# A change to a kernel

A Trainium2 kernel in raw Bass. Each change is traced through the code before it is run; then its result is given, and at the end why.

## The inputs

From the reference program:

~~~python
D_MODEL = 1024
BATCH = 1
SEQ = 512
DEPTH = 2
NORM_EPS = 1e-6
D_FF = 2816
FFN_RES_SCALE = 0.5
REL_BUCKETS = 32
REL_MAX_DIST = 128
GDN_HEADS = 4
GDN_DK = 128
GDN_DV = 128
GDN_CONV = 4
GDN_CHUNK = 64
NSA_HEADS = 8
NSA_GROUPS = 2
NSA_DK = 96
NSA_DV = 64
CMP_LEN = 32
CMP_STRIDE = 16
CMP_HIDDEN = 256
SEL_LEN = 64
SEL_TOPK = 16
WINDOW = 512
Q_BLOCK = 128
GLA_HEADS = 4
GLA_DK = 64
GLA_DV = 128
GLA_RANK = 16
GLA_TAU = 16
GLA_CHUNK = 16
N_BRANCH = 3
MASK_VALUE = -1e30
D_IN = sum(width for _, width in IN_COLUMNS)
kernel_name = "hybrid_gdn_nsa_gla_macaron"
~~~

The reference program's inputs, by name, type and shape:

~~~text
x: float32 [1, 512, 1024]
rel_bias: float32 [32, 8]
ffn1_norm_pre: float32 [2, 1024]
ffn1_w_gate_up: float32 [2, 1024, 5632]
ffn1_w_down: float32 [2, 2816, 1024]
ffn1_norm_post: float32 [2, 1024]
mix_norm_pre: float32 [2, 1024]
w_in: float32 [2, 1024, 8432]
gdn_conv_w: float32 [2, 4, 1536]
gdn_a_log: float32 [2, 4]
gdn_dt_bias: float32 [2, 4]
gdn_norm_w: float32 [2, 128]
nsa_pe_k: float32 [2, 32, 96]
nsa_cmp_k_w1: float32 [2, 3072, 256]
nsa_cmp_k_w2: float32 [2, 256, 96]
nsa_pe_v: float32 [2, 32, 64]
nsa_cmp_v_w1: float32 [2, 2048, 256]
nsa_cmp_v_w2: float32 [2, 256, 64]
gla_gate_w: float32 [2, 16, 256]
gla_gate_b: float32 [2, 256]
gla_norm_w: float32 [2, 128]
w_branch_gdn: float32 [2, 512, 1024]
w_branch_nsa: float32 [2, 512, 1024]
w_branch_gla: float32 [2, 512, 1024]
w_out: float32 [2, 1024, 1024]
mix_norm_post: float32 [2, 1024]
ffn2_norm_pre: float32 [2, 1024]
ffn2_w_gate_up: float32 [2, 1024, 5632]
ffn2_w_down: float32 [2, 2816, 1024]
ffn2_norm_post: float32 [2, 1024]
~~~

## The kernel

This version passes the check below. Parts that the changes do not touch are left out, as marked.

~~~python
from contextlib import ExitStack
import concourse.bass as bass
from concourse import mybir
F32 = mybir.dt.float32
F32R = mybir.dt.float32r
ALU = mybir.AluOpType
ACT = mybir.ActivationFunctionType
AX = mybir.AxisListType.X
P = 128
D = 1024
S = 512
DEPTH = 2
FF = 2816
NT = S // P
KD = D // P
# ... lines 16 to 18 left out
GDN_H = 4
GDN_C = 64
NSA_H = 8
# ... lines 22 to 25 left out
NCMP = 31
CMP_LEN = 32
CMP_STRIDE = 16
# ... lines 29 to 37 left out
RLEN = 1024
WLEN = RLEN - P
PARAM_COLS = {}
_at = 0
for _name, _n in (("ffn1_pre", KD), ("mix_pre", KD), ("ffn2_pre", KD), ("conv", 48), ("gdn_norm", 1),
# ... lines 43 to 55 left out
def sbuf(nc, name, shape, dtype):
    return nc.sbuf_tensor(f"{name}_{nc.next_id()}", shape, dtype)
def phase(nc, names):
    return {n: nc.alloc_semaphore(name=f"{n}_{nc.next_id()}") for n in names}
def retire(nc, sems):
    nums = sorted(s.num for s in sems.values())
    first = nums[0]
    for a, b in zip(nums, nums[1:] + [None]):
        if b != a + 1:
            nc.sync.sem_clear(range(first, a + 1))
            first = b
# ... lines 67 to 69 left out
def load(nc, out, in_):
    s = phase(nc, ["load"])
# ... lines 72 to 83 left out
    e.matmul(out, w_hi, m_hi, start=start, stop=False, skip_group_check=True)
    e.matmul(out, w_lo, m_hi, start=False, stop=False, skip_group_check=True)
    return e.matmul(out, w_hi, m_lo, start=False, stop=stop, skip_group_check=True)
HALF = 4
STREAM = []
FIRST_JOB = {}
def _stream():
    column = lambda kind, n: [(kind, n, i) for i in range(2)]
    gate = lambda b, chunk: [("gate", (b, chunk), i) for i in range(2)]
    merge = lambda b, chunk: gate(b, chunk) + [("branch", (b, chunk), 0)]
    heads = [j for half in range(4) for j in
             [x for c in range(3) for x in column("gla", 3 * half + c)] + merge(0, half)]
    for name, jobs in (("gdn_prepare", [x for c in range(3) for x in gate(2, c)]),
                       ("gdn", [x for n in range(NSA_CHUNKS) for x in column("nsa", n)]),
                       ("gdn_out", gate(2, 3)),
                       ("compress", [x for c in range(4, KD) for x in merge(0, c)]),
                       ("heads", heads),
                       ("gla_prepare", [x for c in range(4, KD) for x in gate(2, c)]),
                       ("gla", [x for c in range(KD) for x in merge(1, c)]),
                       ("last", [("branch", (2, c), 0) for c in range(KD)])):
        FIRST_JOB[name] = len(STREAM)
        STREAM.extend(jobs)
_stream()
# ... lines 107 to 118 stand in the diff
        for job in jobs:
            self.sum_of.append(n)
            n += job[5]
        self.branches = [n for n, x in enumerate(sums) if x[0] == "branch"]
        self.stores = [n for n, x in enumerate(sums) if x[0] in ("store", "tanh")]
    def width(self, j):
        return HALF * (self.jobs[j][0] if j < self.n else P)
    def load(self, e, j):
        w = self.width(j)
        if j - 1 - self.split > 0:
            e.wait_ge(self.s["b_lo"], j - 1 - self.split)
        e.dma_start(self.raw[:, j % 2, 0:w], self.src(j)[:, 0:w]).then_inc(self.s[f"b_raw{j % 2}"], 16)
    def loads(self, e):
        for j in range(self.loaded, self.n + 2):
            self.load(e, j)
        self.loads_done(e)
    def loads_done(self, e):
        slot = (self.n + 1) % 2
        if n := (self.n + 1) // 2 + 1 - self.loaded // 2:
            e.wait_ge(self.s[f"b_raw{slot}"], 16 * n)
    def hi(self, e, j):
        n = self.width(j)
        if j >= self.loaded:
            e.wait_ge(self.s[f"b_raw{j % 2}"], 16 * (j // 2 + 1 - self.loaded // 2))
        if j >= 2:
            e.wait_ge(self.s["b_acc"], j - 1)
        e.copy(self.hi_[:, j % 2, 0:n], self.raw[:, j % 2, 0:n]).then_inc(self.s["b_hi"], 1)
    def lo(self, e, j):
        n = self.width(j)
        e.wait_ge(self.s["b_hi"], j + 1 - self.split)
        e.tensor_tensor(self.lo_[:, j % 2, 0:n], self.raw[:, j % 2, 0:n], self.hi_[:, j % 2, 0:n].bitcast(F32),
                        ALU.subtract).then_inc(self.s["b_lo"], 1)
    def bank(self, n):
        return self.banks[n % len(self.banks)]
    def mm(self, e, j, part=None):
        w, m_hi, m_lo, k0, first, last = self.jobs[j]
        if j >= self.split and part != 1:
            e.wait_ge(self.s["b_lo"], j + 1 - self.split)
        m = self.sum_of[j]
        if first and m >= len(self.banks) and part != 1:
            self._read(e, m - len(self.banks))
        for k in range(HALF // 2 if part == 1 else 0, HALF // 2 if part == 0 else HALF):
            ins = mm3(e, self.bank(m)[0:w, :], self.hi_[:, j % 2, k * w:(k + 1) * w], self.lo_[:, j % 2, k * w:(k + 1) * w],
                      m_hi[:, k0 + k, :], m_lo[:, k0 + k, :], first and k == 0, last and k == HALF - 1)
        if part != 0:
            ins.then_inc(self.s["b_acc"], 1)
# ... lines 165 to 171 left out
    def out(self, e, n):
        kind, dst = self.sums[n]
        if kind == "branch":
            return
        self._sum_ready(e, n)
        if kind == "gate":
            done = [b for b in self.branches if b < n]
            if done:
                e.wait_ge(self.s["b_pr"], len(done))
            e.activation(self.sg[:, :], self.bank(n)[:, :], ACT.Tanh, scale=0.5).then_inc(self.s["b_out"], 1)
        else:
            i = self.stores.index(n)
            if i >= 2:
                e.wait_ge(self.s[f"b_st{i % 2}"], 16 * (i // 2))
            w = dst.shape[0]
            if kind == "tanh":
                e.activation(self.stage[0:w, i % 2, :], self.bank(n)[0:w, :], ACT.Tanh, scale=0.5).then_inc(self.s["b_out"], 1)
            else:
                e.copy(self.stage[0:w, i % 2, :], self.bank(n)[0:w, :]).then_inc(self.s["b_out"], 1)
            self._read(e, n)
            e.dma_start(dst, self.stage[0:w, i % 2, :]).then_inc(self.s[f"b_st{i % 2}"], 16)
    def product(self, e, n):
        i = self.branches.index(n)
        first, chunk = self.sums[n][1]
# ... lines 196 to 198 left out
        if first:
            out = self.merged[:, bass.ds(chunk, 1), :].rearrange("p a n -> p (a n)")
        elif i:
# ... lines 202 to 204 left out
    def add(self, e, n):
        i = self.branches.index(n)
        first, chunk = self.sums[n][1]
        if first:
# ... lines 209 to 216 left out
def column_jobs(w, h_hi, h_lo):
    return [(w, h_hi, h_lo, i * HALF, i == 0, i == 1) for i in range(2)]
def merge_jobs(h_hi, h_lo, o_hi, o_lo, chunk, first):
    jobs = column_jobs(P, h_hi, h_lo) + [(P, o_hi, o_lo, 0, True, True)]
    return jobs, [("gate", None), ("branch", (first, chunk))]
def norm_transpose(nc, C, w_pre, h_hi, h_lo, raw, first):
    s = phase(nc, ["xn0", "xn1", "tr", "hi", "first0", "first1"])
    x, ps, rstd = C["x"], C["ps"], C["rstd"]
    with ExitStack() as ctx:
        xn = ctx.enter_context(sbuf(nc, "nt_xn", [P, NT, D], F32))
        with nc.Block() as block:
            @block.sync
            def _(e):
                load_first(e, s, raw, first)
            @block.scalar
            def _(e):
                for t in range(NT):
                    for half in range(2):
                        e.wait_ge(s["tr"], 2 * t + half + 1)
                        for b in range(4):
                            k = 4 * half + b
                            ins = e.mul(h_hi[:, k, t * P:(t + 1) * P], ps[2 * t + half][:, b * P:(b + 1) * P], w_pre[:, k:k + 1])
# ... lines 239 to 244 left out
            def _(e):
                for t in range(0, NT, 2):
                    e.tensor_scalar(xn[:, t, :], x[:, t, :], rstd[:, t:t + 1], None, ALU.mult).then_inc(s["xn0"], 1)
                for t in range(NT):
                    for half in range(2):
                        e.wait_ge(s["hi"], 2 * t + half + 1)
                        for b in range(4):
                            k = 4 * half + b
                            e.scalar_tensor_tensor(out=h_lo[:, k, t * P:(t + 1) * P], in0=ps[2 * t + half][:, b * P:(b + 1) * P],
                                                   scalar=w_pre[:, k:k + 1], in1=h_hi[:, k, t * P:(t + 1) * P].bitcast(F32),
# ... lines 255 to 267 left out
def load_first(e, s, raw, first):
    for u in range(2):
        n = first[u].shape[-1]
        e.dma_start(raw[:, u, 0:n], first[u]).then_inc(s[f"first{u}"], 16)
    for u in range(2):
        e.wait_ge(s[f"first{u}"], 16)
def weight_buffers(nc, ctx):
    hi = ctx.enter_context(sbuf(nc, "w_hi", [P, 2, D], F32R))
    lo = ctx.enter_context(sbuf(nc, "w_lo", [P, 2, D], F32R))
    return hi, lo
def ffn_gate_up(nc, C, l, raw, w_gu, h_hi, h_lo, a_hi, a_lo, first):
    s = phase(nc, ["raw0", "raw1", "hi0", "hi1", "lo0", "lo1", "acc0", "acc1", "silu", "act", "ahi", "alo", "first0", "first1"])
    ps = C["ps"]
    with ExitStack() as ctx:
        hi, lo = weight_buffers(nc, ctx)
        sg = ctx.enter_context(sbuf(nc, "sg", [P, S], F32))
        a32 = ctx.enter_context(sbuf(nc, "a32", [P, S], F32))
        RAW, HI, LO, ACC = ([s[n + "0"], s[n + "1"]] for n in ("raw", "hi", "lo", "acc"))
        FREE = [s["silu"], s["act"]]
        with nc.Block() as block:
            @block.sync
            def _(e):
                for u in range(2):
                    e.sem_inc(RAW[u], 16)
                with e.Fori(1, KF) as it:
                    for u in range(2):
                        e.wait_ge(LO[u], it + 1)
                        e.dma_start(raw[:, u, :], w_gu[l, it, u]).then_inc(RAW[u], 16)
                for u in range(2):
                    e.wait_ge(LO[u], KF + 1)
                load_first(e, s, raw, first)
            @block.tensor
            def _(e):
                for u in range(2):
                    e.sem_inc(ACC[u], 1)
                with e.Fori(0, KF) as it:
                    for u in range(2):
# ... lines 305 to 307 left out
                        for k in range(KD):
                            ins = mm3(e, ps[u][:, :], hi[:, u, k * P:(k + 1) * P], lo[:, u, k * P:(k + 1) * P],
                                      h_hi[:, k, :], h_lo[:, k, :], k == 0, k == KD - 1)
                        ins.then_inc(ACC[u], 1)
            @block.scalar
            def _(e):
                def split_hi(it, u):
                    e.wait_ge(RAW[u], 16 * (it + 1))
                    e.wait_ge(ACC[u], it + 1)
                    e.copy(hi[:, u, :], raw[:, u, :]).then_inc(HI[u], 1)
                e.sem_inc(s["silu"], 1)
                def silu(it):
                    e.wait_ge(ACC[0], it + 2)
                    e.wait_ge(s["act"], it + 1)
                    e.activation(sg[:, :], ps[0][:, :], ACT.Silu).then_inc(s["silu"], 1)
# ... lines 323 to 327 left out
                with e.Fori(0, KF - 1) as it:
                    split_hi(it + 1, 0)
                    silu(it)
                    split_hi(it + 1, 1)
                    a_hi_copy(it)
                silu(KF - 1)
                a_hi_copy(KF - 1)
            @block.vector
            def _(e):
                for n in ("lo0", "lo1", "act", "alo"):
                    e.sem_inc(s[n], 1)
                def split_lo(it, u):
                    e.wait_ge(HI[u], it + 1)
                    e.tensor_tensor(lo[:, u, :], raw[:, u, :], hi[:, u, :].bitcast(F32), ALU.subtract).then_inc(LO[u], 1)
                def act(it):
                    e.wait_ge(ACC[1], it + 2)
                    e.wait_ge(s["silu"], it + 2)
# ... lines 345 to 359 left out
def contract(nc, C, l, raw, w_rows, kc, m_hi, m_lo, w_post, res):
    s = phase(nc, ["raw0", "raw1", "hi0", "hi1", "lo0", "lo1", "used0", "used1", "wp", "wpr", "y0", "y1", "tr", "sq", "ss",
                   "sqrt", "rstd", "t", "x0", "x1", "ssx", "rsx"])
    ps, x, rstd_x = C["ps"], C["x"], C["rstd"]
    pairs = kc // 2
    with ExitStack() as ctx:
        hi, lo = weight_buffers(nc, ctx)
# ... lines 367 to 373 left out
        RAW, HI, LO, USED = ([s[n + "0"], s[n + "1"]] for n in ("raw", "hi", "lo", "used"))
        with nc.Block() as block:
            @block.sync
            def _(e):
                for u in range(2):
                    e.sem_inc(RAW[u], 16)
                with e.Fori(1, pairs) as it:
                    for u in range(2):
                        e.wait_ge(LO[u], it + 1)
                        e.dma_start(raw[:, u, :], w_rows[l, it, u]).then_inc(RAW[u], 16)
# ... lines 384 to 390 left out
            def _(e):
                with e.Fori(0, pairs) as it:
                    for u in range(2):
                        e.wait_ge(RAW[u], 16 * (it + 1))
                        e.wait_ge(USED[u], it + 1)
                        e.copy(hi[:, u, :], raw[:, u, :]).then_inc(HI[u], 1)
# ... lines 397 to 400 left out
                def squares(t):
                    e.wait_ge(s["tr"], t + 1)
                    for half in range(2):
                        n = 2 * t + half
                        if n >= 2:
                            e.wait_ge(s["sq"], n - 1)
                        e.activation(junk[:, half, :], ps[n][:, :], ACT.Square, accum_out=ssq[:, t, half:half + 1]).then_inc(s["sq"], 1)
# ... lines 408 to 414 left out
                squares(0)
                for t in range(NT):
                    if t + 1 < NT:
                        squares(t + 1)
# ... lines 419 to 427 left out
            def _(e):
                e.sem_inc(LO[0], 1)
                e.sem_inc(LO[1], 1)
                with e.Fori(0, pairs) as it:
                    for u in range(2):
                        e.wait_ge(HI[u], it + 1)
                        e.tensor_tensor(lo[:, u, :], raw[:, u, :], hi[:, u, :].bitcast(F32), ALU.subtract).then_inc(LO[u], 1)
# ... lines 435 to 463 left out
            def _(e):
                e.sem_inc(USED[0], 1)
                e.sem_inc(USED[1], 1)
                def pair(it, first, last):
                    for u in range(2):
                        e.wait_ge(HI[u], it + 1)
                        e.wait_ge(LO[u], it + 2)
                        for c in range(KD):
                            ins = mm3(e, ps[c][:, :], hi[:, u, c * P:(c + 1) * P], lo[:, u, c * P:(c + 1) * P],
                                      m_hi[:, 2 * it + u, :], m_lo[:, 2 * it + u, :], first and u == 0, last and u == 1)
                        ins.then_inc(USED[u], 1)
                pair(0, True, False)
                with e.Fori(1, pairs - 1) as it:
                    pair(it, False, False)
                pair(pairs - 1, False, True)
                e.wait_ge(s["y0"], KD // 2)
                e.wait_ge(s["y1"], KD // 2)
                for t in range(NT):
                    for c in range(KD):
                        ins = e.transpose(ps[2 * t + c // 4][:, (c % 4) * P:(c % 4 + 1) * P], yT[:, c, t * P:(t + 1) * P], C["ident"])
                    ins.then_inc(s["tr"], 1)
    retire(nc, s)
def ffn(nc, C, l, w_pre, w_gu, w_down, w_post):
    with ExitStack() as outer:
        a_hi = outer.enter_context(sbuf(nc, "a_hi", [P, KF, S], F32R))
        a_lo = outer.enter_context(sbuf(nc, "a_lo", [P, KF, S], F32R))
        raw = raw_buffer(nc, outer)
        with ExitStack() as ctx:
            h_hi = ctx.enter_context(sbuf(nc, "h_hi", [P, KD, S], F32R))
            h_lo = ctx.enter_context(sbuf(nc, "h_lo", [P, KD, S], F32R))
# ... lines 494 to 501 stand in the diff
        RAW, HI, LO, ACC, FREE = ([s[n + "0"], s[n + "1"]] for n in ("raw", "hi", "lo", "acc", "free"))
        def over(e, n, body, first=0):
            if n - first == 1:
                body(first)
            elif n > first:
                with e.Fori(first, n) as it:
                    body(it)
        def starts():
            seen, out = [0, 0], []
            for iters, widths, _, _ in runs:
                out.append(tuple(seen))
                for u in range(len(widths)):
                    seen[u] += iters
            return out
        BASE = starts()
        with nc.Block() as block:
            @block.sync
            def _(e):
                for u in range(2):
                    e.sem_inc(RAW[u], 16)
                for run, ((iters, widths, src, _), base) in enumerate(zip(runs, BASE)):
                    def body(it):
                        for u, w in enumerate(widths):
# ... lines 525 to 530 stand in the diff
                    e.sem_inc(ACC[u], 1)
                for (iters, widths, _, _), base in zip(runs, BASE):
                    def body(it):
                        for u, w in enumerate(widths):
                            e.wait_ge(HI[u], it + (base[u] + 1))
                            e.wait_ge(LO[u], it + (base[u] + 2))
                            e.wait_ge(FREE[u], it + (base[u] + 1))
                            for k in range(KD):
                                ins = mm3(e, ps[u][0:w, :], hi[:, u, k * w:(k + 1) * w], lo[:, u, k * w:(k + 1) * w],
                                          h_hi[:, k, :], h_lo[:, k, :], k == 0, k == KD - 1)
                            ins.then_inc(ACC[u], 1)
                    over(e, iters, body)
            @block.scalar
            def _(e):
                e.sem_inc(FREE[0], 1)
                for (iters, widths, _, dst), base in zip(runs, BASE):
                    def split_hi(it, u):
                        n = KD * widths[u]
                        e.wait_ge(RAW[u], 16 * it + 16 * (base[u] + 1))
                        e.wait_ge(ACC[u], it + (base[u] + 1))
                        e.copy(hi[:, u, 0:n], raw[:, u, 0:n]).then_inc(HI[u], 1)
                    def out0(it):
                        e.wait_ge(ACC[0], it + (base[0] + 2))
                        e.copy(dst(it, 0), ps[0][0:widths[0], :]).then_inc(FREE[0], 1)
# ... lines 555 to 564 left out
            def _(e):
# ... lines 566 to 568 left out
                for (iters, widths, _, dst), base in zip(runs, BASE):
                    def split_lo(it, u):
                        n = KD * widths[u]
                        e.wait_ge(HI[u], it + (base[u] + 1))
                        e.tensor_tensor(lo[:, u, 0:n], raw[:, u, 0:n], hi[:, u, 0:n].bitcast(F32), ALU.subtract).then_inc(LO[u], 1)
# ... lines 574 to 587 left out
def merge_last(nc, C, l, w_stream, gla_gates, o_hi, o_lo, g_hi, g_lo, raw, first):
    s = phase(nc, Background.SEMS + ["tg0", "tg1", "ghi", "first0", "first1"])
    ps, merged = C["ps"], C["merged"]
    sums = [("branch", (False, c)) for c in range(KD)]
    bg = Background(C, s, w_stream, l, FIRST_JOB["last"], [(P, o_hi, o_lo, 0, True, True)] * KD, sums, [ps[0], ps[1]])
    with ExitStack() as ctx:
        tg = ctx.enter_context(sbuf(nc, "tanh_gate", [P, 2, KD // 2, S], F32))
        with nc.Block() as block:
            @block.sync
            def _(e):
# ... lines 598 to 601 left out
                load_first(e, s, raw, first)
            @block.gpsimd
            def _(e):
                bg.lo(e, 1)
                for c in range(KD):
                    if c + 2 <= bg.n:
                        bg.lo(e, c + 2)
                    bg.add(e, c)
            @block.tensor
            def _(e):
                for c in range(KD):
                    bg.mm(e, c)
# ... lines 614 to 643 left out
def gated_output(nc, C, o_raw, z, norm_w, o_hi, o_lo, stream, jobs, sums):
    s = phase(nc, Background.SEMS + ["sq", "ss", "ln", "rs", "silu", "a", "b", "hi"])
    ps = C["ps"]
    H = 4
    bg = Background(C, s, *stream, jobs, sums, [ps[4]])
    with ExitStack() as ctx:
# ... lines 650 to 652 left out
        with nc.Block() as block:
# ... lines 654 to 657 left out
            def _(e):
                for j in range(1, bg.n + 1):
                    bg.lo(e, j)
            @block.scalar
            def _(e):
                if jobs:
                    bg.hi(e, 1)
                e.activation(sz[:, :, :], z, ACT.Silu).then_inc(s["silu"], 1)
# ... lines 666 to 680 left out
            @block.tensor
            def _(e):
                if jobs:
                    bg.mm(e, 0)
                for h in range(H):
                    e.wait_ge(s["sq"], h + 1)
                    e.matmul(ps[h][:, :], C["ones"], sq[:, h, :], start=True, stop=True).then_inc(s["ss"], 1)
                if jobs:
                    bg.mm(e, 1)
            @block.vector
            def _(e):
                e.wait_ge(s["silu"], 1)
                for h in range(H):
                    e.wait_ge(s["rs"], h + 1)
                    e.scalar_tensor_tensor(out=rs[:, h, :], in0=o_raw[:, h, :], scalar=norm_w, in1=rs[:, h, :],
                                           op0=ALU.mult, op1=ALU.mult).then_inc(s["a"], 1)
                    e.wait_ge(s["a"], h + 1)
                    e.tensor_tensor(sz[:, h, :], sz[:, h, :], rs[:, h, :], ALU.mult).then_inc(s["b"], 1)
                for h in range(H):
                    e.wait_ge(s["hi"], h + 1)
                    e.tensor_tensor(o_lo[:, h, :], sz[:, h, :], o_hi[:, h, :].bitcast(F32), ALU.subtract)
    retire(nc, s)
def gdn_prepare(nc, C, prm, pT, miscT, qkv, ba, beta, g, stream, jobs, sums):
# ... lines 704 to 712 stand in the diff
        ny = ctx.enter_context(sbuf(nc, "sp_ny", [P, NT, 4], F32))
        ea = ctx.enter_context(sbuf(nc, "exp_a_log", [P, 4], F32))
        eb = ctx.enter_context(sbuf(nc, "exp_b", [P, NT, 4], F32))
        w = prm["conv"]
        with nc.Block() as block:
            @block.sync
            def _(e):
                bg.loads(e)
# ... lines 721 to 736 stand in the diff
                e.wait_ge(s["ba"], 1)
                e.tensor_tensor(y[:, :, :], ba[:, :, 4:8], prm["dt_bias"].unsqueeze(1).to_broadcast([P, NT, 4]), ALU.add).then_inc(s["y"], 1)
                e.wait_ge(s["y"], 1)
                e.tensor_scalar(ny[:, :, :], y[:, :, :], -1.0, None, ALU.mult).then_inc(s["ny"], 1)
                e.wait_ge(s["ny"], 1)
                e.tensor_tensor(ny[:, :, :], ny[:, :, :], y[:, :, :], ALU.min).then_inc(s["my"], 1)
                conv(0)
                conv(1)
                e.wait_ge(s["eb"], 1)
# ... lines 746 to 752 stand in the diff
                e.wait_ge(s["sp"], 1)
                e.wait_ge(s["ea"], 1)
                e.scalar_tensor_tensor(out=g[:, :, :], in0=y[:, :, :], scalar=-1.0, in1=ea[:, :].unsqueeze(1).to_broadcast([P, NT, 4]),
                                       op0=ALU.mult, op1=ALU.mult)
                for c in range(2 * GDN_H):
# ... lines 758 to 770 stand in the diff
                e.activation(ea[:, :], prm["a_log"], ACT.Exp).then_inc(s["ea"], 1)
                e.wait_ge(s["ba"], 1)
                e.activation(eb[:, :, :], ba[:, :, 0:4], ACT.Exp, scale=-1.0).then_inc(s["eb"], 1)
                e.wait_ge(s["my"], 1)
                e.activation(ny[:, :, :], ny[:, :, :], ACT.Exp).then_inc(s["ex"], 1)
                bg.hi(e, 0)
# ... lines 777 to 783 stand in the diff
                for c in range(4):
# ... lines 785 to 795 stand in the diff
            @block.gpsimd
            def _(e):
                bg.lo(e, 0)
                bg.lo(e, 1)
                for c in range(2 * GDN_H):
                    e.wait_ge(s["silu"], c + 1)
                    if c >= 4:
                        e.wait_ge(s["ss"], c - 3)
                    e.tensor_tensor(sq[:, c % 4, :], qkv[:, c, :], qkv[:, c, :], ALU.mult).then_inc(s["sq"], 1)
                    if c + 2 <= bg.n:
                        bg.lo(e, c + 2)
            @block.tensor
            def _(e):
                for t in range(NT):
                    ins = e.transpose(ps[7][:, t * P:t * P + 80], miscT[:, t * P:(t + 1) * P], C["ident"][0:80, 0:80])
                ins.then_inc(s["tr"], 1)
                def squares(c):
                    e.wait_ge(s["sq"], c + 1)
                    if c >= 4:
                        e.wait_ge(s["ln"], c - 3)
# ... lines 816 to 826 stand in the diff
                   "kk", "kq", "dtm", "at", "L0", "bbeta", "trk", "trv", "kde", "ken", "vb", "lv", "b1t", "T", "U", "q", "qs",
                   "uq", "wu", "u", "wt", "vs", "vn", "o", "st", "S", "os"] + Background.SEMS)
    ps = C["ps"]
    bg = Background(C, s, *stream, jobs, sums, [ps[6], ps[7]])
    H = GDN_H
    HB = lambda ap: ap.rearrange("p (h c) -> p h c", h=H)
    cols = bass.ts(t, P)
    (qt, kt, vt, gb, DT, DN, EG, L, AT, B, Tm, U, Q, u, wT, kd, vb, kbe, qd, vn, St, sm) = (
        W[n] for n in ("qt", "kt", "vt", "gb", "DT", "DN", "EG", "L", "AT", "B", "Tm", "U", "Q", "u", "wT", "kd", "vb",
                       "kbe", "qd", "vn", "St", "sm"))
    qkv, beta, g, o_raw = W["qkv"], W["beta"], W["g"], W["o_raw"]
    gc, ekd, egc, beg, bt, gt = (sm[:, i, :] for i in range(6))
    lvl = lambda n: C["lvl"][:, n * P:(n + 1) * P].unsqueeze(1).to_broadcast([P, H, P])
    bc = lambda ap: ap.unsqueeze(1).to_broadcast([P, H, P])
    NL = 6
    with nc.Block() as block:
        @block.sync
        def _(e):
            bg.loads(e)
        @block.gpsimd
        def _(e):
            bg.lo(e, 1)
            e.wait_ge(s["L0"], H)
            for n in range(NL):
                e.tensor_tensor(B[:, n, :, :], L[:, :, :], lvl(n), ALU.mult).then_inc(s["lv"], 1)
                bg.lo(e, n + 2)
            for j in range(NL + 2, bg.n + 1):
                bg.lo(e, j)
# ... lines 855 to 918 left out
        def _(e):
            e.copy(kt[:, :, :], qkv[:, H:2 * H, cols]).then_inc(s["kt"], 1)
            bg.hi(e, 1)
            e.copy(qt[:, :, :], qkv[:, 0:H, cols]).then_inc(s["qt"], 1)
            e.wait_ge(s["gcb"], 1)
            e.activation(EG[:, :, :], HB(ps[1][:, :]), ACT.Exp).then_inc(s["eg"], 1)
            e.copy(vt[:, :, :], qkv[:, 2 * H:3 * H, cols]).then_inc(s["vt"], 1)
# ... lines 926 to 947 left out
        def _(e):
            bg.mm(e, 0, 0)
# ... lines 950 to 956 left out
            bg.mm(e, 0, 1)
# ... lines 958 to 972 left out
            bg.mm(e, 1)
# ... lines 974 to 978 left out
            bg.mm(e, 2)
            for n in range(1, NL):
# ... lines 981 to 986 left out
                bg.mm(e, n + 2, 0)
# ... lines 988 to 997 left out
                bg.mm(e, n + 2, 1)
# ... lines 999 to 1007 left out
            bg.mm(e, NL + 2, 0)
# ... lines 1009 to 1011 left out
            for c in range(2):
                rows = slice(c * GDN_C, (c + 1) * GDN_C)
                if c:
                    bg.mm(e, NL + 3, 0)
# ... lines 1016 to 1019 left out
                bg.mm(e, NL + 2 + c, 1)
# ... lines 1021 to 1023 left out
                    e.matmul(out, St[:, h, :], qd[:, h, rows], start=True, stop=False)
                    ins = e.matmul(out, vn[rows, h, :], AT[rows, h, rows], start=False, stop=True)
                ins.then_inc(s["o"], 1)
                for h in range(H):
                    ins = e.matmul(HB(ps[0][:, :])[:, h, :], kd[rows, h, :], vn[rows, h, :], start=True, stop=True)
                ins.then_inc(s["st"], 1)
    retire(nc, s)
def gdn(nc, C, prm, l, wd, h_hi, h_lo, miscT, ba, o_hi, o_lo, nsa_rows, gla_gates):
    H = GDN_H
    with ExitStack() as ctx:
        sb = lambda n, shape: ctx.enter_context(sbuf(nc, n, shape, F32))
        z = sb("gdn_z", [P, H, S])
        qkv = sb("gdn_qkv", [P, 3 * H, S])
        beta = sb("gdn_beta", [P, NT, 4])
        g = sb("gdn_g", [P, NT, 4])
        o_raw = sb("gdn_o", [P, H, S])
        with ExitStack() as c2:
            pT = c2.enter_context(sbuf(nc, "gdn_pT", [P, 3 * H, 4 + S], F32))
            w_gdn = wd["w_gdn"]
            with ExitStack() as c3:
                raw = raw_buffer(nc, c3)
                norm_transpose(nc, C, prm["mix_pre"], h_hi, h_lo, raw, [w_gdn[l, u] for u in range(2)])
                zero(nc, pT[:, :, 0:4])
# ... lines 1047 to 1053 stand in the diff
                sums.append(("tanh", gla_gates[c]))
            gdn_prepare(nc, C, prm, pT, miscT, qkv, ba, beta, g, (wd["w_stream"], l, FIRST_JOB["gdn_prepare"]), jobs, sums)
        with ExitStack() as c2:
            W = {"qkv": qkv, "beta": beta, "g": g, "o_raw": o_raw}
            for k, n in enumerate(("qt", "kt", "vt", "gb", "DT", "DN", "EG", "L")):
                W[n] = C["merged"][:, k, :].rearrange("p (h c) -> p h c", h=H)
            for n in ("AT", "Tm", "U", "Q", "u", "wT", "kd", "vb", "kbe", "qd", "vn", "St"):
                W[n] = c2.enter_context(sbuf(nc, "gdn_" + n, [P, H, P], F32))
            W["B"] = c2.enter_context(sbuf(nc, "gdn_B", [P, 6, H, P], F32))
            W["sm"] = c2.enter_context(sbuf(nc, "gdn_sm", [P, 6, 4], F32))
            zero(nc, W["St"][:, :, :])
            with nc.Fori(0, NT) as t:
                jobs, sums = [], []
                per_tile = NSA_CHUNKS // NT
                for c in range(per_tile):
                    n = per_tile * t + c
                    jobs += column_jobs(NDK, h_hi, h_lo)
                    sums.append(("store", nsa_rows[bass.ds(n, 1)].rearrange("a p n -> (a p) n")))
                gdn_tile(nc, C, W, t, (wd["w_stream"], l, 2 * per_tile * t + FIRST_JOB["gdn"]), jobs, sums)
        gated_output(nc, C, o_raw, z[:, :, :], prm["gdn_norm"], o_hi, o_lo, (wd["w_stream"], l, FIRST_JOB["gdn_out"]),
                     column_jobs(P, h_hi, h_lo), [("tanh", gla_gates[3])])
def nsa_compress(nc, C, prm, l, wd, nsa_rows, early, miscT, gates, vnat, kcT, vc, stream, jobs, sums):
    kT, vT = early[:, 0:NSA_G, :], early[0:NDV, NSA_G:4 * NSA_G, :]
    s = phase(nc, Background.SEMS + ["early", "g0", "g1", "trg", "gate", "gate2", "tr0", "tr1", "v0", "v1", "xk", "xv", "wk0", "wk1", "wv0", "wv1", "usedk0",
                   "usedk1", "usedv0", "usedv1", "hk", "hv", "hid", "kc", "vc", "kcs"])
    ps = C["ps"]
    bg = Background(C, s, *stream, jobs, sums, [ps[6], ps[7]])
    LB = 8
    NB = CMP_LEN // LB
    with ExitStack() as ctx:
# ... lines 1084 to 1090 left out
        with nc.Block() as block:
            @block.sync
            def _(e):
# ... lines 1094 to 1097 left out
                for b in range(NB):
                    for w, wx, key in ((wk, "w_ck", "k"), (wv, "w_cv", "v")):
# ... lines 1100 to 1103 left out
                        e.dma_start(w[:, b % 2, :, :], wd[wx][l, :, b * LB:(b + 1) * LB, :]).then_inc(s[f"w{key}{b % 2}"], 16)
# ... lines 1105 to 1112 left out
            def _(e):
                bg.lo(e, 1)
                bg.lo(e, 2)
                for j in range(3, bg.n + 1):
                    bg.lo(e, j)
# ... lines 1118 to 1120 left out
            def _(e):
                bg.mm(e, 0)
                for t in range(NT):
                    ins = e.transpose(ps[7][:, t * P:t * P + 80], miscT[:, t * P:(t + 1) * P], C["ident"][0:80, 0:80])
                ins.then_inc(s["trg"], 1)
                bg.mm(e, 1)
# ... lines 1127 to 1135 left out
                bg.mm(e, 2)
                e.wait_ge(s["xk"], NSA_G)
                e.wait_ge(s["xv"], NSA_G)
                for b in range(NB):
# ... lines 1140 to 1146 left out
                    bg.mm(e, 2 * b + 3)
# ... lines 1148 to 1154 left out
                    bg.mm(e, 2 * b + 4)
                bg.mm(e, 2 * NB + 3)
# ... lines 1157 to 1192 left out
            def _(e):
                def blocks(x, pe, out, sem):
                    for g in range(NSA_G):
                        for half in range(2):
                            pos = slice(half * CMP_STRIDE, (half + 1) * CMP_STRIDE)
                            src = x[:, g, half * CMP_STRIDE:half * CMP_STRIDE + NCMP * CMP_STRIDE]
                            ins = e.tensor_tensor(out[:, pos, g, :], src.rearrange("p (n j) -> p j n", j=CMP_STRIDE),
# ... lines 1200 to 1212 left out
def nsa_heads(nc, C, W, grp, stream, jobs, sums):
    s = phase(nc, Background.SEMS + ["q", "k0", "k1", "v", "vcs", "bias", "biasc", "gst", "sc", "scw", "scc", "lg", "lgw", "mx", "ex", "rc", "rg", "pn", "tr",
                   "pts", "ptc", "ptw", "o", "ohi", "olo"])
    ps = C["ps"]
    bg = Background(C, s, *stream, jobs, sums, [ps[2]])
# ... lines 1218 to 1225 left out
    with nc.Block() as block:
        @block.gpsimd
        def _(e):
            bg.lo(e, 1)
            e.tensor_copy(vs[:, :, :, :], vnat[:, :, bass.ds(grp, 1), :, :].rearrange("p b a t d -> p b (a t) d")).then_inc(s["v"], 1)
            e.tensor_copy(vcs[:, :], vc[:, bass.ds(grp, 1), :].rearrange("p a d -> p (a d)")).then_inc(s["vcs"], 1)
            for j in range(2, bg.n + 1):
                bg.lo(e, j)
# ... lines 1234 to 1249 left out
        def _(e):
# ... lines 1251 to 1268 left out
            def values(i):
# ... lines 1270 to 1283 left out
                bg.mm(e, i + 1, 1)
# ... lines 1285 to 1298 left out
            bg.mm(e, 0)
            scores(0)
            for i in range(len(items)):
                if i + 1 < len(items):
                    scores(i + 1)
                bg.mm(e, i + 1, 0)
                values(i)
            for j in range(len(items) + 1, len(jobs)):
                bg.mm(e, j)
# ... lines 1308 to 1404 left out
def nsa(nc, C, prm, l, wd, h_hi, h_lo, miscT, nsa_rows, gla_rows, bias, biasc, d_hi, d_lo, o_hi, o_lo):
    def merge(chunk):
        return merge_jobs(h_hi, h_lo, d_hi, d_lo, chunk, True)
    with ExitStack() as ctx:
        sb = lambda n, shape: ctx.enter_context(sbuf(nc, n, shape, F32))
        W = {"o_hi": o_hi, "o_lo": o_lo, "bias": bias, "biasc": biasc}
# ... lines 1411 to 1414 left out
        with ExitStack() as c2:
# ... lines 1416 to 1420 left out
            nsa_compress(nc, C, prm, l, wd, nsa_rows, early, miscT, gates, vnat, kcT, vc,
                         (wd["w_stream"], l, FIRST_JOB["compress"]), jobs, sums)
        with ExitStack() as c2:
# ... lines 1424 to 1428 left out
            with nc.Fori(0, NSA_G) as grp:
                jobs, sums = [], []
                for pr in range(2):
                    for c in range(3):
                        jobs += column_jobs(P, h_hi, h_lo)
# ... lines 1434 to 1436 left out
                nsa_heads(nc, C, W, grp, (wd["w_stream"], l, len(jobs) * grp + FIRST_JOB["heads"]), jobs, sums)
def gla_prepare(nc, C, prm, miscT, pT, q1, k1, qd, kd, ebc, gla_rows, stream, jobs, sums):
    s = phase(nc, Background.SEMS + ["lg", "x", "nx", "m", "ex", "ln", "ls", "cs", "d", "e", "pT"])
    ps = C["ps"]
    bg = Background(C, s, *stream, jobs, sums, ps[2:6])
    NC_ = S // GLA_C
    with ExitStack() as ctx:
# ... lines 1444 to 1447 left out
        with nc.Block() as block:
            @block.tensor
            def _(e):
                for c in range(2):
                    ins = e.matmul(ps[c][:, :], prm["gla_w"][64:80, c * P:(c + 1) * P], miscT[64:80, :], start=True, stop=True)
                ins.then_inc(s["lg"], 1)
                for j in range(bg.n):
                    bg.mm(e, j)
# ... lines 1456 to 1464 left out
            def _(e):
                for j in range(1, bg.n + 1):
                    bg.lo(e, j)
# ... lines 1468 to 1527 left out
def gla_tile(nc, C, W, t, stream, jobs, sums):
    s = phase(nc, Background.SEMS + ["k1", "kd", "vt", "qd", "eb", "trk", "trv", "kn", "vn", "at", "ats", "kv", "S", "o", "carry", "os", "q1"])
    ps = C["ps"]
# ... lines 1531 to 1534 left out
    bg = Background(C, s, *stream, jobs, sums, [ps[7], ps[1]])
# ... lines 1536 to 1538 left out
    with nc.Block() as block:
# ... lines 1540 to 1543 left out
        def _(e):
            for j in range(1, 6):
                bg.lo(e, j)
            bg.add(e, bg.branches[0])
            bg.lo(e, 6)
# ... lines 1549 to 1594 left out
        def _(e):
            bg.mm(e, 0)
# ... lines 1597 to 1609 left out
            bg.mm(e, 1)
# ... lines 1611 to 1619 left out
            for j in range(2, 5):
                bg.mm(e, j)
# ... lines 1622 to 1624 left out
            for h in range(H):
# ... lines 1626 to 1631 left out
                if h == 1:
                    bg.mm(e, 5)
            ins.then_inc(s["o"], 1)
    retire(nc, s)
def gla(nc, C, prm, l, wd, h_hi, h_lo, miscT, gla_rows, gla_gates, n_hi, n_lo, o_hi, o_lo):
    with ExitStack() as ctx:
        sb = lambda n, shape: ctx.enter_context(sbuf(nc, n, shape, F32))
        W = {}
        pT = W["pT"] = sb("gla_pT", [P, 12, S])
        o_raw = W["o_raw"] = sb("gla_o", [P, GLA_H, S])
        with ExitStack() as c2:
# ... lines 1643 to 1645 left out
            for c in range(4, KD):
                jobs += column_jobs(P, h_hi, h_lo)
                sums.append(("tanh", gla_gates[c]))
            gla_prepare(nc, C, prm, miscT, pT, W["q1"], W["k1"], W["qd"], W["kd"], W["ebc"], gla_rows,
                        (wd["w_stream"], l, FIRST_JOB["gla_prepare"]), jobs, sums)
# ... lines 1651 to 1654 left out
            with nc.Fori(0, NT) as t:
                jobs, sums = [], []
                for c in range(2):
                    chunk = 2 * t + c
                    j, m = merge_jobs(h_hi, h_lo, n_hi, n_lo, chunk, False)
                    jobs, sums = jobs + j, sums + m
                gla_tile(nc, C, W, t, (wd["w_stream"], l, len(jobs) * t + FIRST_JOB["gla"]), jobs, sums)
        gated_output(nc, C, o_raw, pT[:, 8:12, :], prm["gla_norm"], o_hi, o_lo, (wd["w_stream"], l, FIRST_JOB["last"]), [], [])
def start(nc, C, cst, consts, x_in, rel_bias, one_hot, scratch, bias_dram, biasc_dram):
    s = phase(nc, ["tb", "mask", "oh", "row", "rows", "st", "ld", "flip", "out", "x", "c", "ssq", "sqrt", "st_bias", "st_biasc"])
    ps, x, rstd = C["ps"], C["x"], C["rstd"]
    with ExitStack() as ctx:
# ... lines 1667 to 1675 left out
        with nc.Block() as block:
            @block.sync
            def _(e):
# ... lines 1679 to 1684 left out
                src = bass.AP(scratch.tensor, 0, [[1, P], [RLEN, NSA_H], [1, WLEN]])
                e.dma_start(wt[:, :, :], src).then_inc(s["ld"], 16)
# ... lines 1687 to 1716 left out
            def _(e):
# ... lines 1718 to 1724 left out
                for h in range(NSA_H):
# ... lines 1726 to 1728 left out
                    src = wt[:, h, CMP_LEN - 1:CMP_LEN - 1 + NT * P]
# ... lines 1730 to 1735 left out
def trunk(nc, x_in, rel_bias, consts, one_hot, params, wd, out, scratch):
    with ExitStack() as ctx:
# ... lines 1738 to 1747 left out
        ps = [ctx.enter_context(nc.psum_tensor(f"ps{i}", [P, S], F32)) for i in range(8)]
        C = {n: cst[:, a:b] for n, (a, b) in CONST_COLS.items()}
        C["x"], C["ps"], C["rstd"] = x, ps, rstd_x
        start(nc, C, cst, consts, x_in, rel_bias, one_hot, scratch, bias, biasc)
        with nc.Fori(0, DEPTH) as l:
            s = phase(nc, ["p"])
# ... lines 1754 to 1760 left out
            ffn(nc, C, l, prm["ffn1_pre"], wd["w_gu1"], wd["w_down1"], wd["post1"])
            with ExitStack() as cm:
                merged = cm.enter_context(sbuf(nc, "merged", [P, KD, S], F32))
                with ExitStack() as ch:
                    h_hi = ch.enter_context(sbuf(nc, "m_h_hi", [P, KD, S], F32R))
                    h_lo = ch.enter_context(sbuf(nc, "m_h_lo", [P, KD, S], F32R))
                    miscT = ch.enter_context(sbuf(nc, "miscT", [80, S], F32))
# ... lines 1768 to 1774 left out
                    gdn(nc, C, prm, l, wd, h_hi, h_lo, miscT, ba, o_hi, o_lo, nsa_rows, gla_gates)
                    with ExitStack() as cb:
                        n_hi = cb.enter_context(sbuf(nc, "n_hi", [P, 4, S], F32R))
                        n_lo = cb.enter_context(sbuf(nc, "n_lo", [P, 4, S], F32R))
                        nsa(nc, C, prm, l, wd, h_hi, h_lo, miscT, nsa_rows, gla_rows, bias, biasc, o_hi, o_lo, n_hi, n_lo)
                        gla(nc, C, prm, l, wd, h_hi, h_lo, miscT, gla_rows, gla_gates, n_hi, n_lo, o_hi, o_lo)
                    raw = raw_buffer(nc, ch)
                    merge_last(nc, C, l, wd["w_stream"], gla_gates, o_hi, o_lo, h_hi, h_lo, raw, [wd["w_out"][l, 0, u] for u in range(2)])
                    contract(nc, C, l, raw, wd["w_out"], KD, h_hi, h_lo, wd["mix_post"], 1.0)
            ffn(nc, C, l, prm["ffn2_pre"], wd["w_gu2"], wd["w_down2"], wd["post2"])
        s = phase(nc, ["out"])
# ... lines 1786 to 1821 left out
def kernel(**inputs):
# ... lines 1823 to 1860 left out
    arrays["w_misc"] = tiles(misc, 80)[:, 0]
# ... lines 1862 to 1864 left out
    arrays["w_stream"] = np.zeros((L, STREAM_N, P, HALF * P), np.float32)
    for j, (kind, n, part) in enumerate(STREAM):
        w = streamed[kind][:, n] if kind in ("nsa", "gla") else streamed[kind, n[0]][:, n[1]]
        cols = HALF * (NDK if kind == "nsa" else P)
        arrays["w_stream"][:, j, :, 0:cols] = w[:, :, part * cols:(part + 1) * cols]
# ... lines 1870 to 1872 left out
    def put(name, v, rows=slice(0, P)):
        lo, hi = PARAM_COLS[name]
        prm[:, rows, lo:hi] = v
    for name, key in (("ffn1_pre", "ffn1_norm_pre"), ("mix_pre", "mix_norm_pre"), ("ffn2_pre", "ffn2_norm_pre")):
        put(name, a[key].reshape(L, KD, P).transpose(0, 2, 1))
    put("conv", a["gdn_conv_w"].reshape(L, 4, 12, P).transpose(0, 3, 1, 2).reshape(L, P, 48))
# ... lines 1879 to 1893 left out
    scratch = nc.dram_tensor("bias_rows", (NSA_H, RLEN), F32, kind="Internal").ap()
    trunk(nc, t["x"], t["rel_bias"], t["consts"], t["one_hot"], t["params"], t, out, scratch)
    return run(nc, [arrays], core_ids=[0]).results[0]["out"]
~~~

## The check

Each version is built for the chip and then run in the instruction-level simulator with its race detector on. The run must end, and the outputs must be finite and agree with the reference within bounds. A version can fail by a data race, a semaphore race, a deadlock, NaN or inf, wrong values, a read of memory that it has not written, or a refusal by the build. The simulator fills memory that was never written with NaN and refuses most reads of bytes that still belong to an earlier tile.

## Change 1, to the kernel above

~~~diff
--- before.py
+++ after.py
@@ -107,12 +107,12 @@
 STREAM_N = len(STREAM) + 2
 class Background:
     SEMS = ["b_raw0", "b_raw1", "b_hi", "b_lo", "b_acc", "b_out", "b_pr", "b_add", "b_st0", "b_st1"]
-    def __init__(self, C, s, w_stream, l, first_job, jobs, sums, banks, started=True):
+    def __init__(self, C, s, w_stream, l, first_job, jobs, sums, banks, started=(2, 1)):
         self.C, self.s, self.jobs, self.sums, self.banks = C, s, jobs, sums, banks
         self.src = lambda j: w_stream[l, first_job + j]
         self.n = len(jobs)
         assert self.n % 2 == 0
-        self.loaded, self.split = (2, 1) if started else (0, 0)
+        self.loaded, self.split = started
         self.raw, self.hi_, self.lo_, self.stage, self.sg, self.pr = C["bg"]
         self.merged = C["merged"]
         self.sum_of, n = [], 0
@@ -494,8 +494,8 @@
             norm_transpose(nc, C, w_pre, h_hi, h_lo, raw, [w_gu[l, 0, u] for u in range(2)])
             ffn_gate_up(nc, C, l, raw, w_gu, h_hi, h_lo, a_hi, a_lo, [w_down[l, 0, u] for u in range(2)])
         contract(nc, C, l, raw, w_down, KF, a_hi, a_lo, w_post, 0.5)
-def project(nc, C, raw, h_hi, h_lo, runs):
-    s = phase(nc, ["raw0", "raw1", "hi0", "hi1", "lo0", "lo1", "acc0", "acc1", "free0", "free1"])
+def project(nc, C, raw, h_hi, h_lo, runs, first):
+    s = phase(nc, ["raw0", "raw1", "hi0", "hi1", "lo0", "lo1", "acc0", "acc1", "free0", "free1", "first0", "first1"])
     ps = C["ps"]
     with ExitStack() as ctx:
         hi, lo = weight_buffers(nc, ctx)
@@ -525,6 +525,7 @@
                             e.wait_ge(LO[u], it + (base[u] + 1))
                             e.dma_start(raw[:, u, 0:KD * w], src(it, u)).then_inc(RAW[u], 16)
                     over(e, iters, body, first=1 if run == 0 else 0)
+                load_first(e, s, C["bg"][0], first)
             @block.tensor
             def _(e):
                 for u in range(2):
@@ -704,9 +705,9 @@
     s = phase(nc, Background.SEMS + ["conv", "silu", "sq", "ss", "ln", "rs", "tr", "ba", "y", "ny", "my", "ex", "lg", "eb", "ea", "b1", "sp"])
     ps = C["ps"]
     QKV = 3 * GDN_H
-    bg = Background(C, s, *stream, jobs, sums, [ps[4], ps[5], ps[6]], started=False)
+    bg = Background(C, s, *stream, jobs, sums, [ps[4], ps[5], ps[6]], started=(2, 0))
     with ExitStack() as ctx:
-        cv = ctx.enter_context(sbuf(nc, "cv", [P, 2, S], F32))
+        cv = ctx.enter_context(sbuf(nc, "cv", [P, 3, S], F32))
         sq = ctx.enter_context(sbuf(nc, "l2_sq", [P, 4, S], F32))
         rs = ctx.enter_context(sbuf(nc, "l2_rs", [P, 2 * GDN_H, S], F32))
         y = ctx.enter_context(sbuf(nc, "sp_y", [P, NT, 4], F32))
@@ -721,16 +722,16 @@
             @block.vector
             def _(e):
                 def conv(c):
-                    if c >= 2:
-                        e.wait_ge(s["silu"], c - 1)
+                    if c >= 3:
+                        e.wait_ge(s["silu"], c - 2)
                     for n, j in enumerate(range(3, -1, -1)):
                         src = pT[:, c, 1 + j:1 + j + S]
                         wj = w[:, j * QKV + c:j * QKV + c + 1]
                         if n == 0:
-                            e.tensor_scalar(cv[:, c % 2, :], src, wj, None, ALU.mult).then_inc(s["conv"], 1)
+                            e.tensor_scalar(cv[:, c % 3, :], src, wj, None, ALU.mult).then_inc(s["conv"], 1)
                         else:
                             e.wait_ge(s["conv"], 4 * c + n)
-                            e.scalar_tensor_tensor(out=cv[:, c % 2, :], in0=src, scalar=wj, in1=cv[:, c % 2, :],
+                            e.scalar_tensor_tensor(out=cv[:, c % 3, :], in0=src, scalar=wj, in1=cv[:, c % 3, :],
                                                    op0=ALU.mult, op1=ALU.add).then_inc(s["conv"], 1)
                 e.wait_ge(s["tr"], 1)
                 e.tensor_copy(ba[:, :, :], ps[7][:, :].rearrange("p (t c) -> p t c", t=NT)[:, :, 0:80]).then_inc(s["ba"], 1)
@@ -746,7 +747,7 @@
                 e.tensor_scalar(eb[:, :, :], eb[:, :, :], 1.0, None, ALU.add).then_inc(s["b1"], 1)
                 e.wait_ge(s["b1"], 1)
                 e.reciprocal(beta[:, :, :], eb[:, :, :])
-                for c in range(2, 10):
+                for c in range(2, 11):
                     conv(c)
                 e.wait_ge(s["lg"], 1)
                 e.scalar_tensor_tensor(out=y[:, :, :], in0=y[:, :, :], scalar=0.0, in1=ny[:, :, :], op0=ALU.max, op1=ALU.add).then_inc(s["sp"], 1)
@@ -758,13 +759,12 @@
                     e.wait_ge(s["rs"], c + 1)
                     e.scalar_tensor_tensor(out=qkv[:, c, :], in0=qkv[:, c, :], scalar=(P ** -0.5 if c < GDN_H else 1.0),
                                            in1=rs[:, c, :], op0=ALU.mult, op1=ALU.mult).then_inc(s["sp"], 1)
-                for c in range(10, QKV):
-                    conv(c)
+                conv(11)
             @block.scalar
             def _(e):
                 def silu(c):
                     e.wait_ge(s["conv"], 4 * (c + 1))
-                    e.activation(qkv[:, c, :], cv[:, c % 2, :], ACT.Silu).then_inc(s["silu"], 1)
+                    e.activation(qkv[:, c, :], cv[:, c % 3, :], ACT.Silu).then_inc(s["silu"], 1)
                 def log_norm(c):
                     e.wait_ge(s["ss"], c + 1)
                     e.activation(rs[:, c, :], ps[c % 4][:, :], ACT.Ln, bias=C["eps"]).then_inc(s["ln"], 1)
@@ -777,7 +777,7 @@
                 bg.hi(e, 1)
                 for c in range(2 * GDN_H):
                     silu(c)
-                    if c + 2 <= bg.n:
+                    if c + 2 < bg.n:
                         bg.hi(e, c + 2)
                 e.wait_ge(s["ex"], 1)
                 e.activation(ny[:, :, :], ny[:, :, :], ACT.Ln, bias=C["one"]).then_inc(s["lg"], 1)
@@ -785,11 +785,13 @@
                     log_norm(c)
                 for c in range(4, 2 * GDN_H):
                     log_norm(c)
+                bg.out(e, 0)
+                bg.out(e, 1)
                 for c in range(2 * GDN_H):
                     e.wait_ge(s["ln"], c + 1)
                     e.activation(rs[:, c, :], rs[:, c, :], ACT.Exp, scale=-0.5).then_inc(s["rs"], 1)
-                for n in range(len(sums)):
-                    bg.out(e, n)
+                bg.out(e, 2)
+                bg.hi(e, bg.n)
                 for c in range(2 * GDN_H, QKV):
                     silu(c)
                 bg.stored(e)
@@ -816,11 +818,12 @@
                     e.matmul(ps[c % 4][:, :], C["ones"], sq[:, c % 4, :], start=True, stop=True).then_inc(s["ss"], 1)
                 bg.mm(e, 0)
                 bg.mm(e, 1)
-                for c in range(4):
+                for c in range(2 * GDN_H):
                     squares(c)
-                    bg.mm(e, c + 2)
-                for c in range(4, 2 * GDN_H):
-                    squares(c)
+                    if c < 2:
+                        bg.mm(e, c + 2)
+                    elif c >= 4:
+                        bg.mm(e, c // 2 + 2, c % 2)
     retire(nc, s)
 def gdn_tile(nc, C, W, t, stream, jobs, sums):
     s = phase(nc, ["qt", "kt", "vt", "gb", "gcb", "gc", "gcs", "dt0", "dt1", "dn0", "dn1", "eg", "egc", "ekd", "kd0", "qd",
@@ -1047,7 +1050,8 @@
                 project(nc, C, raw, h_hi, h_lo, [
                     (6, (P, P), lambda it, u: w_gdn[l, 2 * it + u], lambda it, u: pT[:, 2 * it + u, 4:4 + S]),
                     (2, (P, P), lambda it, u: w_gdn[l, 2 * it + (12 + u)], lambda it, u: z[:, 2 * it + u, :]),
-                    (1, (80,), lambda it, u: wd["w_misc"][l], lambda it, u: miscT[:, :])])
+                    (1, (80,), lambda it, u: wd["w_misc"][l], lambda it, u: miscT[:, :])],
+                    [wd["w_stream"][l, FIRST_JOB["gdn_prepare"] + u] for u in range(2)])
             jobs, sums = [], []
             for c in range(3):
                 jobs += column_jobs(P, h_hi, h_lo)
~~~

### Trace

1. Hunks in order.
 - `Background.__init__`: `started` becomes a tuple `(loaded, split)`, default `(2, 1)`.
 - `project`: new argument `first`, new semaphores `first0`, `first1`.
 - `project` sync queue: `load_first(e, s, C["bg"][0], first)` after the weight loads.
 - `gdn_prepare`: `started=(2, 0)`; `cv` grows from 2 to 3 slots of S F32.
 - `conv(c)`: slot `c % 3`, wait `silu >= c - 2` from c = 3.
 - Vector order: convs 2..10 come before the gate math; only `conv(11)` stays at the end.
 - `silu(c)` reads `cv[:, c % 3, :]`.
 - Scalar loop: `c + 2 < bg.n` replaces `c + 2 <= bg.n`.
 - Scalar tail: `out(0)`, `out(1)` before the Exp loop; `out(2)` and `bg.hi(e, bg.n)` after it.
 - Tensor loop: jobs 2 and 3 after squares 0 and 1; jobs 4 and 5 in halves after squares 4..7.
 - `gdn`: passes stream jobs 0 and 1 of `gdn_prepare` to `project`.

2. Tuple default. Other printed callers omit `started`, so they still get `(2, 1)`, as `True` gave. The only caller that passed `False` now passes `(2, 0)`. Closed.

3. Prefetch in `project`. Who writes raw slots 0 and 1 before `hi(0)` and `hi(1)` read them, given that `if j >= self.loaded` now skips their raw wait? `load_first` issues both DMAs on `first0` and `first1`, then waits for 16 on each. The Trainium skill's DMA page says that only the full 16 means that all data has landed. The sync queue therefore leaves the `project` block after the data. Each source is one `w_stream` row of width HALF * P = 512 columns, matching `width(j)`. Both semaphores are fresh names in `phase`. Closed.

4. Loads in `gdn_prepare`. `jobs` is three `column_jobs`, so n = 6. `loads` runs j = 2..7.
 - j = 2 waits `b_lo >= 1`, so `lo(0)` has read raw slot 0, and it came after `hi(0)` through `b_hi`.
 - j = 4 waits `b_lo >= 3`; j = 7 waits `b_lo >= 6`.
 - `hi(2)` waits `b_raw0 >= 16 * (1 + 1 - 1) = 16`, the first load of that slot; `hi(6)` waits 48, the third.
 - `loads_done` waits `b_raw1 >= 16 * (7 // 2 + 1 - 1) = 48`, for j = 3, 5, 7.
 The counts match.

5. `cv` with three slots. Is a slot overwritten before its silu reads it? conv(3) writes slot 0 and waits `silu >= 1`, which is silu(0). conv(10) writes slot 1 and waits `silu >= 8`, so silu(7) is done. conv(11) writes slot 2 and waits `silu >= 9`, which is silu(8). `silu(c)` waits `conv >= 4 * (c + 1)`. The extra slot costs 2 KiB per partition; the total cannot be formed from the printed lines. The ordering closes.

6. Tensor order. c = 0 gives job 2; c = 1 gives job 3; c = 4, 5 give job 4 halves 0 and 1; c = 6, 7 give job 5 halves. All six jobs are issued once, and each half-1 call carries the `b_acc` increment. Sums 0..2 use ps[4], ps[5], ps[6], while squares use ps[0..3], so no bank is shared. Job 2 needs `b_lo >= 3`, from gpsimd's c = 0 trip; job 3 needs 4, from c = 1. `hi(5)` on the scalar queue at c = 3 waits `b_acc >= 4`, met by job 3 after squares(1). No circle up to here.

7. The moved `hi(6)`. How many `b_hi` increments come before the log norms? `bg.hi(e, 0)` and `bg.hi(e, 1)` give 2. The loop with `c + 2 < 6` gives hi(2), hi(3), hi(4), hi(5) at c = 0..3. The total is 6. `hi(6)` is now issued after `bg.out(e, 2)`, which follows all eight log norms and all eight Exp activations.

8. Does the gpsimd queue move its matching `lo(6)` too? Its block has no hunk: `if c + 2 <= bg.n: bg.lo(e, c + 2)`. Trips: c = 0 issues lo(2), c = 1 lo(3), c = 2 lo(4), c = 3 lo(5), and c = 4 issues lo(6), because 6 <= 6. `lo(6)` holds `e.wait_ge(self.s["b_hi"], j + 1 - self.split)`, which with split = 0 is `b_hi >= 7`. The increment count before the scalar tail is 6, so gpsimd stands at c = 4, after the square of c = 4.

9. Can the scalar queue reach `hi(6)` with gpsimd standing there? `s["sq"]` has reached 5. `squares(5)` on the tensor queue waits `sq >= 6`, which the c = 5 trip of gpsimd would give. That trip lies behind lo(6) in the same queue, which runs its waits in program order. So `ss` stops at 5, from squares 0..4.
 `log_norm(5)` waits `ss >= 6`. The scalar queue stops there, before the Exp loop, before `out(2)` and before `hi(6)`.

10. Is there any other source for the missing counts? `b_hi` is incremented only in `hi`, on the scalar queue. `sq` is incremented only in this gpsimd loop. `ss` is incremented only in `squares`. The circle is closed: gpsimd lo(6) needs scalar hi(6); that needs log_norm(5); that needs squares(5); that needs gpsimd's square of c = 5, behind lo(6). In the old order `hi(6)` was issued after silu(4), ahead of every log norm, and its `b_acc >= 5` came from job 4 after squares(2), so no such circle existed.

11. Remaining places. The early `out(0)` and `out(1)` need the sums of jobs 0..3, which finish early; the body of `_sum_ready` is left out. The vector queue also halts, waiting for `rs` at the latest, since the Exp loop is never entered. The sync queue halts at load j = 7 or later, its data unused by then.

12. Ranking. The counts do not depend on timing: lo(6) asks for 7 and only 6 can arrive, on every schedule, in the first trip of the layer loop. The prefetch, the `cv` rotation and the PSUM banks showed no earlier fault on the printed lines. The expected first failure is a hang inside `gdn_prepare`, with gpsimd on `b_hi`, tensor on `sq` and scalar on `ss`.

Verdict before the run: it deadlocks (chance of passing: 3 in 100).

### Result

The version deadlocked.

~~~text
DeadlockException: Deadlock detected!
simulate(): machine quiescent with 23 timeline(s) still parked — deadlock:
  core 0 I-1964: parked on SemWait { wait: SyncWait { sync_type: semaphore, id: 191, ant_name: Some("rs_1798"), wait_mode: sem_ge_imm, wait_value: Some(1), wait_reg: None }, receive_overhead_ns: 7 }
  core 0 I-2037: parked on SemWait { wait: SyncWait { sync_type: semaphore, id: 189, ant_name: Some("ss_1796"), wait_mode: sem_ge_imm, wait_value: Some(6), wait_reg: None }, receive_overhead_ns: 8 }
[cut]
~~~

## Trying a fix

Steps 8 to 10 found it. The parked wait `ss_1796` for 6 is `log_norm(5)`; `rs_1798` for 1 is the vector queue before the Exp loop. The gpsimd queue must issue its last `lo` after all eight squares, matching the moved `bg.hi(e, bg.n)`.

~~~diff
--- before.py
+++ after.py
@@ -805,6 +805,7 @@
                         e.wait_ge(s["ss"], c - 3)
                     e.tensor_tensor(sq[:, c % 4, :], qkv[:, c, :], qkv[:, c, :], ALU.mult).then_inc(s["sq"], 1)
-                    if c + 2 <= bg.n:
+                    if c + 2 < bg.n:
                         bg.lo(e, c + 2)
+                bg.lo(e, bg.n)
             @block.tensor
             def _(e):
~~~

Trips 0 to 3 issue lo(2) to lo(5), and trips 4 to 7 depend only on `silu` and `ss`, so `sq` reaches 8 and the log norms finish. Then hi(6) brings `b_hi` to 7 and releases lo(6). The `b_lo` total stays 7, and load(7) needs only 6. Remaining risks are the SBUF total with the third `cv` slot and the left-out bodies of `_sum_ready` and `_read`; neither shows a fault in the printed lines. Chance of passing: 91 in 100.

The patched version passed the check.

The pass confirms that moving the last `lo` behind the eight squares removes the deadlock; the patched version was not run on a chip. The patch cures the fault and gives up no part of the change, since `hi(6)` already comes after the log norms. Moving `hi(6)` alone ahead of them would not serve: its `b_acc >= 5` needs job 4, whose second half now follows `squares(5)`. The check did not test the change's other hunks one by one.

## Why change 1 failed

A wait must not stand in a queue ahead of work that its own increment needs. This follows from each queue running its waits in program order. Before the change, `hi(6)` was issued after `silu(4)`, ahead of every log norm, so `lo(6)` could stand before the later squares. On a chip the failing version would hang too: the Trainium skill's hang guide lists unsatisfiable semaphore waits as a cause.

The trace in hindsight. Steps 8 to 10 decided it, and they hold.

Step 11 is false in "The sync queue halts at load j = 7 or later". Load 7 waits for `b_lo >= 6`, and `lo(0)` to `lo(5)` give exactly 6. `loads_done` then waits for 48 on `b_raw1`, which loads 3, 5 and 7 supply, so no wait in `bg.loads` blocks.

Step 11 also touches `_sum_ready`, whose body is left out, but the finding does not rest on it. The patched version carries the prefetch and the three `cv` slots, and the check accepted them there.

To carry over. When a producer's step is moved later in one engine's queue, find the matching consumer in every other queue and check that no work the producer now follows stands behind that consumer's wait.
